# A change to a kernel

A Trainium2 kernel in Tile. Each change is traced through the code before it is run; then its result is given, and at the end why.

## The inputs

From the reference program:

~~~python
D_MODEL = 1024
BATCH = 1
SEQ = 1024
DEPTH = 1
N_META = 16
SSM_WIDTH = D_MODEL // 2
SSM_GROUP = 16
SSM_GROUPS = SSM_WIDTH // SSM_GROUP
SSM_STATE = 64
MLSTM_WIDTH = D_MODEL // 2
MLSTM_HEADS = 4
MLSTM_HEAD_DIM = MLSTM_WIDTH // MLSTM_HEADS
MLSTM_CHUNK = 64
QK_CONV = 4
FFN_DIM = 2816
FFN_CONV = 3
NORM_EPS = 1e-6
PAD_LOG_INPUT_GATE = -1e4
IN_WIDTHS = (SSM_WIDTH, MLSTM_WIDTH, MLSTM_WIDTH, MLSTM_WIDTH, MLSTM_WIDTH, MLSTM_HEADS, MLSTM_HEADS, D_MODEL, D_MODEL)
IN_SPLITS = tuple(int(s) for s in np.cumsum(IN_WIDTHS)[:-1])
N_IN = int(sum(IN_WIDTHS))
HEAD_DIM = 64
D_MIX = D_MODEL
RWKV_WIDTH = D_MIX // 2
ATTN_WIDTH = D_MIX - RWKV_WIDTH
RWKV_HEADS = RWKV_WIDTH // HEAD_DIM
ATTN_HEADS = ATTN_WIDTH // HEAD_DIM
W_LORA = max(32, int(round(1.8 * RWKV_WIDTH ** 0.5 / 32)) * 32)
A_LORA = max(32, int(round(1.8 * RWKV_WIDTH ** 0.5 / 32)) * 32)
G_LORA = max(32, int(round(0.6 * RWKV_WIDTH ** 0.8 / 32)) * 32)
ATTN_COLS = 3 * ATTN_WIDTH
def setup_inputs(seed=0):
    out = dict(first_inputs(seed))
    for name, value in second_inputs(seed + 1).items():
        if name != "x":
            out[name + "_2"] = value
    return out
def setup_inputs(seed=0):
    import zlib
    import numpy as np
    out = dict(_drawn_inputs(seed))
    spreads = {}
    factors = {}
    for name, (base, spread) in spreads.items():
        noise = np.random.default_rng([zlib.crc32(name.encode()), seed]).standard_normal(out[name].shape)
        drawn = base * np.exp(spread * noise) if base else spread * noise
        out[name] = jnp.asarray(drawn.astype(out[name].dtype))
    for name, factor in factors.items():
        out[name] = (out[name] * factor).astype(out[name].dtype)
    return out
~~~

## The kernel

This version passes the check below. Parts that the changes do not touch are left out, as marked.

~~~python
import math
from contextlib import ExitStack, contextmanager
import concourse.bass as bass
import concourse.tile as tile
from concourse import mybir
from concourse._compat import with_exitstack
F32 = mybir.dt.float32
F32R = mybir.dt.float32r
I32 = mybir.dt.int32
AF = mybir.ActivationFunctionType
ALU = mybir.AluOpType
AX = mybir.AxisListType
PSUM = bass.MemoryType.PSUM
DRAM = bass.MemoryType.DRAM
P = 128
# ... lines 16 to 19 left out
T2 = 1024
NCK = 130
FF = 2816
NF = 22
EPS = 1e-6
# ... lines 25 to 29 left out
NT = 256
NC = NT // 32
# ... lines 32 to 42 left out
class Build:
    def __init__(self, ctx, tc, I, out, dbg=None):
        self.tc, self.nc, self.I, self.out, self.dbg = tc, tc.nc, I, out, dbg or {}
        self.const = ctx.enter_context(tc.tile_pool(name="const", bufs=1))
        self.glob = ctx.enter_context(tc.tile_pool(name="glob", bufs=1))
        self.tags = {"XHa": (self.glob, 4), "XHb": (self.glob, 4), "XLa": (self.glob, 4), "XLb": (self.glob, 4), "R": (self.glob, 1), "T": (self.glob, 3)}
        self.wp = ctx.enter_context(tc.tile_pool(name="wp", bufs=2))
# ... lines 50 to 58 left out
    def region(self, name, **tags):
        pool = lambda n, b: self.tc.tile_pool(name=n, bufs=b, reuse_waits="tile")
        with pool(name, 1) as p, pool(name + "s", 2) as q, pool(name + "c", 1) as c:
            old = dict(self.tags), self.sm, self.const
            self.sm, self.const = q, c
            self.tags.update({t: (p, n) for t, n in tags.items()})
            yield
            self.tags, self.sm, self.const = old
    @contextmanager
    def then(self, outer, first, tags, second):
        with self.region(outer, Y=8), ExitStack() as a, ExitStack() as b:
# ... lines 70 to 76 left out
        self.pp = ctx.enter_context(self.tc.tile_pool(name="ps", bufs=1, space=PSUM))
        self.use, self.nq = {}, 0
    def bank(self, shape, use):
        tag = self.use.get(use, use)
        return self.pp.tile(shape, F32, tag=tag, name=self.nm("p" + use), bufs=NMM if tag == "m" else 1)
    def slot(self, shape, dtype=F32, name="s", tag="S"):
        if tag in self.turn:
            self.turn[tag] ^= 1
            tag += "ab"[self.turn[tag]]
        pool, n = self.tags[tag]
        return pool.tile(shape, dtype, tag=tag, name=self.nm(name), bufs=n)
# ... lines 88 to 98 left out
    def small(self, shape, dtype=F32, tag="t", bufs=None):
        return self.sm.tile(shape, dtype, tag=tag, name=self.nm(tag), bufs=bufs)
# ... lines 101 to 107 left out
    def dram(self, shape, name="d"):
        n = self.nm(name)
        return self.dr.tile(shape, F32, tag=n, name=n)
    def dump(self, name, ap, view=None):
        if name in self.dbg:
            o = self.dbg[name]
            self.nc.sync.dma_start(out=view(o) if view else o, in_=ap)
    def dma(self, out, in_):
        self.nc.sync.dma_start(out=out, in_=in_)
    def store(self, out, in_):
        self.nc.scalar.dma_start(out=out, in_=in_)
    def tt(self, o, a, b, op, eng=None):
        (eng or self.nc.vector).tensor_tensor(out=o, in0=a, in1=b, op=op)
    def ts(self, o, a, s1, op0, s2=None, op1=None, eng=None):
        kw = {} if op1 is None else {"op1": op1}
        (eng or self.nc.vector).tensor_scalar(out=o, in0=a, scalar1=s1, scalar2=s2, op0=op0, **kw)
    def stt(self, o, a, s, b, op0, op1):
        self.nc.vector.scalar_tensor_tensor(out=o, in0=a, scalar=s, in1=b, op0=op0, op1=op1)
    def act(self, o, a, f, **kw):
        self.nc.scalar.activation(o, a, f, **kw)
# ... lines 128 to 137 left out
        self.tt(lo, src, hi.bitcast(F32), ALU.subtract, eng=lo_eng)
# ... lines 139 to 141 left out
        raw = self.wp.tile([P, kt, m], F32, tag="wraw", name=self.nm("wraw"))
# ... lines 143 to 154 left out
        nc.tensor.matmul(ps, a[0], b[0], start=start, stop=False, **kw)
        nc.tensor.matmul(ps, a[0], b[1], start=False, stop=False, **kw)
        nc.tensor.matmul(ps, a[1], b[0], start=False, stop=stop, **kw)
# ... lines 158 to 167 left out
        self.ident = self.cst([P, P], name="ident")
# ... lines 169 to 171 left out
        self.ones = self.cst([P, P], name="ones")
# ... lines 173 to 202 left out
        def flush():
            nonlocal group, rows
            if not group:
                return
            st = self.wp.tile([P, P], F32, tag="wraw", name=self.nm("pst"))
            if rows < P:
                nc.gpsimd.memset(st, 0.0)
            r = 0
            for _, src, n in group:
                self.dma(out=st[r:r + n, :], in_=src)
                r += n
            ps = self.q_ps([P, P])
            nc.tensor.transpose(ps, st, self.ident)
            t = self.cst([P, rows], name="par")
            nc.vector.tensor_copy(t, ps[:, :rows])
            r = 0
            for name, _, n in group:
                res[name] = t[:, r:r + n]
                r += n
            group, rows = [], 0
# ... lines 223 to 241 left out
    def rstd(self, ps, w, n, out=None):
        nc = self.nc
        nb, bw = self.blocks(w)
# ... lines 245 to 256 left out
    def square_acc(self, acc, src, j, a, b, scale=1.0):
# ... lines 258 to 263 left out
    def square_sum(self, ps, src, start, stop, scale=1.0):
        n = src.shape[1]
        sq = self.small([P, 264], tag="sqs", bufs=3)[:, :n] if n <= 264 else self.small([P, 512], tag="sq", bufs=self.nsq)[:, :n]
        self.act(sq, src, AF.Square, scale=scale)
        self.add_sums(ps, sq, start, stop)
    def rstd_chunk(self, out, acc, a, b, n):
        ps = self.sums_ps()
        self.add_sums(ps, acc[:, a:b], True, True)
        self.rstd(ps, b - a, n, out[:, a:b])
    def load_x(self):
# ... lines 274 to 283 left out
        for g in range(3):
            toks = TOK[3 * g:3 * g + 3]
            g0, g1 = toks[0][0], toks[-1][1]
            for k in range(KD):
# ... lines 288 to 296 left out
                else:
                    sq = self.small([P, 512], tag="sq", bufs=self.nsq)[:, :g1 - g0]
# ... lines 299 to 336 left out
        self.tt(a, ib, rhi.unsqueeze(2).to_broadcast(sh), ALU.mult, eng=g)
        self.tt(b, ib, rlo.unsqueeze(2).to_broadcast(sh), ALU.mult, eng=g)
        self.tt(t, a, b, ALU.add, eng=g)
# ... lines 340 to 343 left out
        self.tt(a, a, b, ALU.add, eng=g)
        self.ts(a, a, 3.1415925, ALU.min, -3.1415925, ALU.max, eng=g)
        self.act(sin, a, AF.Sin, scale=sgn[:, 0:1])
        self.stt(a, a, -1.0, a, ALU.mult, ALU.max)
        self.act(cos, a, AF.Sin, scale=-1.0, bias=self.hpi[:, 0:1])
    def ssm_params(self):
        nc, I, g = self.nc, self.I, self.nc.gpsimd
        G = 32
# ... lines 352 to 355 left out
        st = self.slot([32, 2, 2, 64], name="lst", tag="T")
# ... lines 357 to 359 left out
        ps = self.q_ps([P, 2, G])
# ... lines 361 to 366 left out
        self.dma(out=dt, in_=I["ssm_log_dt"].to_broadcast([P, G]))
        self.exp_small(dt, dt, [P, G])
        r, la, th, nr, ni, zr, zi, den, t0 = self.pack([G] * 9, "sp", "T")
# ... lines 370 to 374 left out
        ais, ain, _ = (v9(t) for t in pk[1])
# ... lines 376 to 422 left out
        self.tt(self.bb, b1, zrb, ALU.mult, eng=g)
        self.tt(bt, b2, zib, ALU.mult, eng=g)
        self.tt(self.bb, self.bb, bt, ALU.add, eng=g)
        self.tt(self.bb2, b2, zrb, ALU.mult, eng=g)
        self.tt(bt, b1, zib, ALU.mult, eng=g)
        self.tt(self.bb2, self.bb2, bt, ALU.subtract, eng=g)
# ... lines 429 to 495 left out
    def ssm_in(self, j):
        nc = self.nc
        w = self.wcol(self.I["w_in"][0], j * P, P, self.par["g_mix_pre"])
        us = self.slot([P, 8, NCK], name="us", tag="T")
# ... lines 500 to 505 left out
        self.dma(out=du, in_=us)
        return du
    def ssm_batch(self, j, du):
# ... lines 509 to 525 left out
        self.tt(sw, sw, sin, ALU.mult, eng=g)
        self.tt(z, z, sw, ALU.add, eng=g)
# ... lines 528 to 533 left out
        self.tt(sw, sw, sin, ALU.mult, eng=g)
# ... lines 535 to 544 left out
        dy = self.dram([P, 8, NCK], "dy")
        self.dma(out=dy, in_=sw)
# ... lines 547 to 563 left out
        self.dma(out=dst[:, F0:], in_=t[:, F0:])
# ... lines 565 to 574 left out
    def rsqrt_small(self, y, x, t):
        self.ts(y.bitcast(I32), x.bitcast(I32), -0.5, ALU.mult, 1597463007.0, ALU.add)
        for _ in range(3):
            self.tt(t, y, y, ALU.mult)
            self.stt(t, t, -0.5, x, ALU.mult, ALU.mult)
            self.stt(y, t, 1.5, y, ALU.add, ALU.mult)
# ... lines 581 to 584 left out
        ps = self.q_ps([P, 9, 2])
# ... lines 586 to 616 left out
    def gate_math(self):
# ... lines 618 to 624 left out
        self.dma(out=bg, in_=self.I["b_gates"].to_broadcast([P, 8]))
# ... lines 626 to 643 left out
        ps = self.q_ps([P, 2, n])
# ... lines 645 to 649 left out
        pt = self.q_ps([n, P])
# ... lines 651 to 667 left out
        pb = self.q_ps([P, 2, n])
# ... lines 669 to 678 left out
        self.dma(out=dm.rearrange("n h t -> (n h) t"), in_=mr)
# ... lines 680 to 685 left out
        self.act(floor, floor, AF.Exp, scale=-1.0)
# ... lines 687 to 703 left out
        self.act(th, c, AF.Tanh, scale=0.5 / s)
        self.stt(c, th, 1.0, c, ALU.add, ALU.mult)
        self.dma(out=dst, in_=c)
    def mlstm_head(self, h):
        nc, g = self.nc, self.g
        qT, kT = (self.slot([P, T1], name="qk", tag="U") for _ in range(2))
        self.dma(out=qT, in_=self.dq[0, h])
        self.dma(out=kT, in_=self.dq[1, h])
        mb = self.slot([P, T1], name="mb", tag="T")
        self.dma(out=mb[:, :16], in_=g["dm"][0:1, h, 0:16].to_broadcast([P, 16]))
        self.dma(out=mb[:, 16:].rearrange("p (n t) -> p n t", t=P),
                 in_=g["dm"][1:, h, :].unsqueeze(0).to_broadcast([P, 8, P]))
        pT = self.slot([P, T1], name="pT")
# ... lines 717 to 723 left out
        self.tt(qs, qs, qT, ALU.mult, eng=nc.gpsimd)
# ... lines 725 to 742 left out
        ss, r, f, t0 = (self.small([P, 9], tag=t) for t in ("ss", "rr", "ff", "t0"))
# ... lines 744 to 746 left out
        for i, (a, b) in enumerate(TOK):
# ... lines 748 to 753 left out
            sq = self.small([P, 512], tag="sq", bufs=self.nsq)
# ... lines 755 to 764 left out
        for q, (x0, x1) in enumerate(((0, 5), (5, 9))):
            den = hv[q][:, :, 128]
# ... lines 767 to 777 left out
        self.dma(out=to[:, F0:], in_=self.dq[2, h][:, F0:])
# ... lines 779 to 831 left out
    def rows(self, weights, rhs, ch, acc, sink, scale, apart, between={}):
        tot = {}
        def one(j, w, ch):
            def f(ci, a, b, ps):
                src = sink(j, a, b, ps)
                if j < KD - 2:
                    self.square_acc(acc, src, j, a, b, scale)
                    return
                if a not in tot:
                    tot[a] = self.sums_ps()
                    self.add_sums(tot[a], acc[:, a:b], True, False)
                self.square_sum(tot[a], src, False, j == KD - 1, scale)
# ... lines 844 to 856 left out
    def mix_out(self, mg, leave):
# ... lines 858 to 875 left out
        def update(a, b, rp, xrs, tag):
            tot = self.sums_ps()
            for j0, xr in zip((0, 4), xrs):
                sq = self.slot([P, 4, 258], name="sq4", tag=tag)[:, :, :b - a]
# ... lines 880 to 890 left out
        def step(i):
            update(*CHF[i], rp[i], residual(*CHF[i], "U", "U"), "T")
            fx.early(CHF[i][0] - F0, CHF[i][1] - F0)
        late = []
# ... lines 895 to 906 left out
    def unit(self, fx, src, c0, dst, fine=False):
        nc, n, pool = self.nc, fx.n, self.nc.gpsimd
        r1 = self.wp.tile([P, 4, 2 * P], F32, tag="wraw", name=self.nm("wra"))
# ... lines 910 to 919 left out
        def piece(a, eng=None):
# ... lines 921 to 924 left out
        self.tt(s1, a21, a22, ALU.add, eng=pool)
        self.tt(s2, s1, a11, ALU.subtract, eng=pool)
        w["s2"] = piece(s2)
        w["s1"] = piece(s1)
        self.tt(a21, a11, a21, ALU.subtract, eng=pool)
        w["s3"] = piece(a21)
        self.tt(a12, a12, s2, ALU.subtract, eng=pool)
        w["s4"] = piece(a12)
        w["a22"] = piece(a22, pool)
        ch = [(0, 256), (256, n)] if fine or n > 512 else [(0, n)]
        acc = {}
        def prod(bank, wn, xn, start=False, stop=True):
# ... lines 937 to 968 left out
        self.nb = 0
# ... lines 970 to 991 left out
    def down(self, hid, w_down, y, last, each=None, after=None, between=None):
# ... lines 993 to 999 left out
            raw = self.wp.tile([P, KD, P], F32, tag="wraw", name=self.nm("wd")) if f % 2 else self.slot([P, KD, P], name="wd", tag="RW")
# ... lines 1001 to 1003 left out
        for f in range(0, NF, 2):
            fs = [load(f), load(f + 1)]
# ... lines 1006 to 1021 left out
    def ffn1(self, fx):
        nc, I, par = self.nc, self.I, self.par
# ... lines 1024 to 1063 left out
    def scales(self):
        par = self.par
# ... lines 1066 to 1074 left out
        self.dma(out=self.mixl, in_=self.I["rwkv_shift_mix_2"][:, 1664:1696].rearrange("o p -> p o"))
# ... lines 1076 to 1103 left out
        self.dma(out=raw, in_=self.I["g_lora_up_2"][0])
# ... lines 1105 to 1133 left out
        self.dma(out=self.dlora[:P], in_=l1)
        l2 = self.shifted(1664, 32, self.mixl[:, 0:1])
        self.act(l2, l2, AF.Tanh, scale=0.5)
        self.dma(out=self.dlora[P:], in_=l2)
# ... lines 1138 to 1140 left out
        self.dma(out=raw, in_=self.dlora[:64, NT * part:NT * part + NT])
# ... lines 1142 to 1168 left out
    def rwkv_unit(self, u, sl):
        nc, v, pool, par = self.nc, self.nc.vector, self.nc.gpsimd, self.par
        part, g = u // 2, u % 2
        t0 = NT * part
        ch = lambda t: t.rearrange("p q (c t) -> p q c t", t=32)
        V, tw, cs, sq, rn = (self.slot([P, 2, NT], name="pr", tag="V") for _ in range(5))
# ... lines 1175 to 1180 left out
        for q, kk, R, K, ta, col in pairs:
            self.dma(out=K, in_=src[1, q].rearrange("p (c t) -> p c t", t=32))
        for q, kk, R, K, ta, col in pairs:
            self.dma(out=R, in_=src[0, q].rearrange("p (c t) -> p c t", t=32))
        self.dma(out=V, in_=src[2].rearrange("q p t -> p q t"))
        for q, kk, R, K, ta, col in pairs:
# ... lines 1187 to 1197 left out
        self.act(tw, cs, AF.Exp, scale=rate)
        self.act(cs, cs, AF.Exp, scale=-rate)
        for e in range(2):
            v.tensor_copy(wd[:, :, :, e], W[64 * e:64 * e + 64, :, :, 31])
        for q, kk, R, K, ta, col in pairs:
            self.ts(kk, K, col("k_k"), ALU.mult)
            self.act(ch(sq)[:, q], kk, AF.Square)
        ps = self.q_ps([P, 2, NT])
        nc.tensor.matmul(ps, self.blk, sq, start=True, stop=True)
        self.ts(rn, ps, 1e-24, ALU.max)
        self.act(sq, rn, AF.Ln)
        self.act(sq, sq, AF.Exp, scale=-0.5)
        self.stt(rn, rn, -0.5, sq, ALU.mult, ALU.mult)
        self.tt(rn, rn, sq, ALU.mult, eng=pool)
        self.stt(rn, rn, 1.5, sq, ALU.add, ALU.mult)
        for q, kk, R, K, ta, col in pairs:
            self.tt(kk, kk, ch(rn)[:, q], ALU.mult)
        x = ch(rn)
        for q, kk, R, K, ta, col in pairs:
# ... lines 1217 to 1219 left out
        for q, kk, R, K, ta, col in pairs:
            self.stt(x[:, q], R, col("r_k"), K, ALU.mult, ALU.mult)
        ps = self.q_ps([P, 2, NT])
        nc.tensor.matmul(ps, self.blk, rn, start=True, stop=True)
# ... lines 1224 to 1226 left out
        flat = lambda t: t.rearrange("p c i t -> p c (i t)")
        for q, kk, R, K, ta, col in pairs:
# ... lines 1229 to 1232 left out
            for e in range(2):
                r = slice(64 * e, 64 * e + 64)
                nc.scalar.copy(LT[2 * q + e][:64], WK[q][r])
# ... lines 1236 to 1238 left out
            for e in range(2):
                r = slice(64 * e, 64 * e + 64)
                self.tt(flat(LT[2 * q + e][64:]), ps[r],
                        self.mk[r].rearrange("p i t -> p (i t)").unsqueeze(1).to_broadcast([64, NC, 64]), ALU.mult)
        dm = self.dram([NC, 4, 32, 32], "dm")
        for h in range(4):
            self.dma(out=dm[:, h].rearrange("c s t -> s c t"), in_=LT[h][96:, :, 0, :])
        M = self.slot([P, 32, 32], name="M", tag="U")
        for i in range(4):
            self.dma(out=M[32 * i:32 * i + 32], in_=dm.rearrange("c h s t -> (c h) s t"))
        Z = self.small([P, 8, 32], tag="Z", bufs=2)
        pool.memset(Z, 0.0)
        for i in range(4):
            pool.memset(Z.rearrange("p k t -> p (k t)")[32 * i:32 * i + 32, i:256:36], -0.5)
# ... lines 1253 to 1259 stand in the diff
        for i in range(4):
            self.dma(out=dz.rearrange("c h (k i) t -> i (c h) k t", i=4)[i], in_=Z[32 * i:32 * i + 32])
        if u < 2:
            return LT, KH, dz, wd
        dl = self.dram([3, 2, P, NC, 2, 32], "dl")
# ... lines 1265 to 1267 left out
    def halves(self, whole, half, one):
# ... lines 1269 to 1271 left out
        return [self.slot([P, NC, 2, 32], name="op", tag=half) for _ in range(2)]
    def rwkv_load(self, u, unit):
        LT, KH, dz, wd = unit
        if u > 1:
            dl, ops = LT, []
            for i in range(3):
                t = self.slot([P, 2, NC, 2, 32], name="op", tag=("XLb" if u % 4 > 1 else "Y") if i < 2 else "XHb" if u < 6 else "K")
# ... lines 1279 to 1285 stand in the diff
        return LT, KH, XT, wd
    def rwkv_state(self, g, c):
        st = self.rstate.setdefault(g, {})
        if c not in st and c < T2 // 32:
            st[c] = self.small([P, 4, 64], tag=f"ST{g}", bufs=3)
            self.dma(out=st[c][64:96], in_=self.dvn[32 * c:32 * c + 32, 2 * g:2 * g + 2, :].rearrange(
                "t q (e v) -> t (q e) v", e=2))
            if c == 0:
                self.nc.gpsimd.memset(st[c][:64], 0.0)
        return st.get(c)
    def rwkv_chain(self, groups, parts):
        nc = self.nc
        todo = [(part, c) for part in parts for c in range(NC)]
        ops, kbs, yv = {}, {}, {}
        def load(part):
            for g in groups:
                ops[g, part] = self.rwkv_load(2 * part + g, self.units[2 * part + g])
# ... lines 1303 to 1305 left out
        def keys(i):
            part, c = todo[i]
            for g in groups:
                KH, pw = ops[g, part][1], views(g)[4]
                for q in range(2):
                    nc.tensor.matmul(pw[:, 2 * q:2 * q + 2].rearrange("p e v -> p (e v)"),
                                     KH[q][:, c].rearrange("p i t -> p (i t)"), self.ident, start=True, stop=True,
# ... lines 1313 to 1319 stand in the diff
        yield
        keep(0)
        yield
        for i, (part, c) in enumerate(todo):
            cg = NC * part + c
            a, ya = 32 * (c // 2), 32 * (c % 4)
            if c == 1 and part < parts[-1]:
                load(part + 1)
            S, nxt, us = {}, {}, {}
            for g in groups:
                pu, LT = views(g)[2], ops[g, part][0]
                for d in range(2):
                    self.rwkv_state(g, cg + d)
                S[g], nxt[g] = self.rwkv_state(g, cg), self.rwkv_state(g, cg + 1)
                for h in range(4):
# ... lines 1335 to 1341 stand in the diff
                XT, pa = ops[g, part][2], views(g)[1]
                for h in range(4):
                    nc.tensor.matmul(pa[:, h], XT[a:a + 32, c % 2, h], us[g][a:a + 32, h], start=True, stop=True,
                                     tile_position=(a, 64))
            yield
            for g in groups:
                nc.vector.tensor_copy(S[g][96:], views(g)[1])
            yield
            for g in groups:
                LT, (pn, _, _, py, _) = ops[g, part][0], views(g)
                for h in range(4):
                    if nxt[g] is not None:
                        nc.tensor.matmul(pn[:, h], kbs[g][:, h], S[g][:, h], start=True, stop=True, tile_position=(0, 0))
# ... lines 1355 to 1357 left out
            if i + 1 < len(todo):
                keys(i + 1)
            yield
            for g in groups:
                pn, _, _, py, _ = views(g)
                if nxt[g] is not None:
# ... lines 1364 to 1370 stand in the diff
                if c % 2:
                    nc.scalar.copy(yv[g][ya - 32:ya + 32], views(g)[3].rearrange("p (q e) v -> p q (e v)", q=2))
                if c % 4 == 3:
                    t0 = NT * part + 128 * (c // 4)
                    self.dma(out=self.dyn[t0:t0 + P, 2 * g:2 * g + 2, :], in_=yv[g])
                    for h in range(4):
                        self.dump("ywkv", yv[g][:, h // 2, 64 * (h % 2):64 * (h % 2) + 64], lambda o: o[t0:t0 + P, 4 * g + h])
# ... lines 1378 to 1384 stand in the diff
        self.units = []
        for u in range(NU):
            if u == 1:
# ... lines 1388 to 1390 left out
            self.units.append(self.rwkv_unit(u, sl))
        with self.tc.high_priority():
            for g in range(2):
                for _ in self.rwkv_chain([g], [0]):
                    pass
    def rwkv_out(self, g, part):
        nc, par, pool = self.nc, self.par, self.nc.gpsimd
# ... lines 1398 to 1408 stand in the diff
        yield
        s, m, r, t = (self.small([P, n], tag=f"gn{i}", bufs=1) for i in range(4))
        nc.vector.tensor_reduce(out=s, in_=y, axis=AX.X, op=ALU.add)
# ... lines 1412 to 1418 stand in the diff
        self.ts(m, s, 1.0 / 64.0, ALU.mult, 64e-5, ALU.add)
        yield
        self.rsqrt_small(r, m, t)
        self.tt(y, y, r.unsqueeze(2).to_broadcast([P, n, 64]), ALU.mult, eng=pool)
        yield
        for q in range(2):
            j = 2 * g + q
            yield
            ps = self.bank([P, nb, P], "t")
            for i in range(nb):
                nc.tensor.transpose(ps[:, i, :], yn[:, i, q], self.ident)
            yield
            b = bons[q][:, 0]
            self.stt(b, ps.rearrange("p i t -> p (i t)"), par["ln_x_w"][:, j:j + 1], b, ALU.mult, ALU.add)
            self.stt(b, b, par["ln_x_b"][:, j:j + 1], bons[q][:, 1], ALU.add, ALU.mult)
            self.dma(out=self.dy[j][:, t0:t0 + NT], in_=b)
            self.dump("yr", b, lambda o: o[j][:, t0:t0 + NT])
    def attn_in(self):
        self.dqkv = self.dram([3, 4, P, T2], "dqkv")
        for i in range(3):
            for j in range(4):
                w = self.wcol(self.I["w_in_2"][0], 1696 + 512 * i + j * P, P, self.par["mix_norm_gain"])
                t = self.slot([P, T2], name="at", tag="T")
# ... lines 1442 to 1445 left out
    def rotary_tables(self):
        nc, pool = self.nc, self.nc.gpsimd
        ii = self.small([P, 4], I32, tag="ii", bufs=1)
        ff = self.small([P, 5], tag="ff", bufs=1)
# ... lines 1450 to 1455 left out
        self.ts(ff[:, 0:1], ff[:, 0:1], -math.log(500000.0) / 8.0, ALU.mult)
        self.exp_small(ff[:, 3:4], ff[:, 0:1], [P, 1], "Y")
# ... lines 1458 to 1485 left out
    def distance_mask(self, pattern, base, cm):
# ... lines 1487 to 1504 left out
        for n in (2, 3):
            self.ts(e, c, float(n), ALU.is_equal, 8.0 * math.log(n), ALU.mult)
            self.tt(m, m, e, ALU.add)
        return m
    def attn_tiles(self):
        pool = self.nc.gpsimd
        self.kl, self.qm = ([self.slot([P, T2], F32R, n, "XHa") for _ in range(2)] for n in ("kl", "qm"))
        self.vx = [self.slot([P, 8, 2, 65], name="vx", tag="XLa") for _ in range(2)]
        for e in range(2):
# ... lines 1514 to 1519 stand in the diff
        r = slice(64 * e, 64 * e + 64)
        kl, qm = self.kl[e], self.qm[e]
        qq, kk = self.slot([P, T2], F32R, "qq", "whi"), self.slot([P, T2], F32R, "kk", "wlo")
        hd[h] = qq, kk
        for i, t in ((0, qq), (1, kk)):
# ... lines 1525 to 1527 left out
            nc.scalar.copy(t, raw)
            if i == 0:
                self.tt(qq[64:], raw[64:], qq[64:].bitcast(F32), ALU.subtract, eng=pool)
                nc.scalar.copy(qm[:64], raw[:64])
            else:
                self.tt(kl[:64], raw[:64], kk[:64].bitcast(F32), ALU.subtract, eng=pool)
            yield None
        yield None
        mx = self.small([P, 9], tag="mx", bufs=2)
        for i in range(8):
            w = (i + 1) * P
            nch = 1 if w <= 512 else 2
            for n in range(nch):
# ... lines 1541 to 1543 left out
                qs = slice(i * P, i * P + P)
                nc.tensor.matmul(ps, qq[:, qs], kk[:, a:bb], start=True, stop=False)
                nc.tensor.matmul(ps, qm[:64, qs], kl[:64, a:bb], start=False, stop=True)
                def later(ps=ps, i=i, n=n, nch=nch, a=a, b=b):
                    nc.vector.tensor_tensor_reduce(
                        out=ps[:, :b - a], in0=ps[:, :b - a], in1=self.mask[:, (7 - i) * P + a:(7 - i) * P + b], scale=1.0,
                        scalar=mx[:, 8:9] if n else -3.0e38, op0=ALU.add, op1=ALU.max,
                        accum_out=mx[:, i:i + 1] if n == nch - 1 else mx[:, 8:9])
                yield later
        pt = self.bank([8, P], "t")
        nc.tensor.transpose(pt, mx[:, :8], self.ident)
        def later():
            mh = self.small([8, 2, P], F32R, tag="mh", bufs=1)
            self.act(mh[:, 0], pt, AF.Copy, scale=-1.0)
            self.stt(mh[:, 1], pt, -1.0, mh[:, 0].bitcast(F32), ALU.mult, ALU.subtract)
            self.dma(out=self.dmx[h].rearrange("r i t -> i r t"), in_=mh.bitcast(F32))
            self.dma(out=qm[64:66].bitcast(F32), in_=self.dmx[h].rearrange("r i t -> r (i t)"))
        yield later
    def attn_values(self, j):
        vT = self.slot([P, T2], name="vT", tag="wraw")
        self.dma(out=vT, in_=self.dqkv[2, j])
        yield
        for h in range(2):
            ps = self.bank([P, 4, P], "t")
            for i in range(4):
                b = 4 * h + i
# ... lines 1570 to 1603 stand in the diff
        pieces = [(h, ch, k) for h in range(8) for ch in range(2) for k in range(4 * ch + 4)]
        chain = self.rwkv_chain([0, 1], [1, 2, 3])
        maxes = lambda h: self.attn_max(h // 2, h % 2, hd)
        def span(ch, k):
            a, b = max(512 * ch, k * P), 512 * ch + 512
            return a, min(a, b - 256), b
        def score(h, ch, k):
            kl, qm, (qq, kk) = self.kl[h % 2], self.qm[h % 2], hd[h]
            a, aa, b = span(ch, k)
            ps = self.mm_ps([P, b - aa])
            ks = slice(k * P, k * P + P)
# ... lines 1615 to 1617 left out
        def masked(h, ch, k, ps):
            a, aa, b = span(ch, k)
            if k % 2 == 0:
                self.pT2 = self.slot([P, T2], name="pT", tag="T")
            pT = self.pT2[:, 512 * (k % 2):512 * (k % 2) + b - a]
            self.tt(pT, ps[:, a - aa:], self.maskT[:, a - k * P:b - k * P], ALU.add)
            return pT
# ... lines 1625 to 1645 stand in the diff
                late.append(f)
        def flush():
            while late:
                late.pop(0)()
        engines = {mybir.EngineType.PE, mybir.EngineType.DVE, mybir.EngineType.Activation}
        with self.tc.manual_schedule(engines=engines):
            for _ in self.attn_values(0):
                pass
            for f in maxes(0):
                if f:
                    f()
            ps, pT, n, mx = score(*pieces[0]), None, 0, None
            for p in range(len(pieces) + 1):
                h, s = p // 12, p % 12
                live = p < len(pieces)
                hop = p >= CHAIN
                if s == 0:
                    mx = maxes(h + 1) if h < 7 else None
                if s == 5 and h % 2 and h < 7:
                    side.append(self.attn_values(h // 2 + 1))
                if hop:
                    next(chain, None)
                if s != 9:
                    step(mx)
                was, ps = ps, score(*pieces[p + 1]) if p + 1 < len(pieces) else None
                w = masked(*pieces[p], was) if live else None
                if hop:
                    next(chain, None)
                    n += 1
                if live:
                    self.act(w, w, AF.Exp, scale=0.125)
                flush()
                if pT is not None:
                    gather(*pieces[p - 1], pT)
                pT = w
                if 3 <= s < 9:
                    step(mx)
                for part in range(4):
                    if n == 24 * part + 2 + (part > 0):
                        side += [self.rwkv_out(g, part) for g in range(2)]
                if side:
                    for _ in range(2):
                        if side and next(side[0], side) is side:
                            side.pop(0)
                flush()
            rest = list(side)
            while True:
                a = next(chain, chain) is chain
                a &= next(chain, chain) is chain
                if a:
                    break
                n += 1
                for g in rest:
                    next(g, None)
            for g in rest + [self.rwkv_out(g, 3) for g in range(2)]:
                for _ in g:
                    pass
    def mix_out2(self, leave):
        nc, n = self.nc, T2 // 2
        ys = []
        for j in range(KD):
            raw = self.slot([P, T2], name="yr", tag="YR")
            self.dma(out=raw, in_=self.dy[j])
            ys.append(self.split(raw, [P, T2], "ys", tag=("V", "XH" if j < 4 else "XL")))
        acc = self.slot([P, T2], name="acc", tag="R")
        self.dx3 = self.dram([KD, P, T2], "dx3")
        x = []
        for j in range(KD):
            x.append(self.slot([P, T2], name="xr", tag="Y"))
# ... lines 1715 to 1721 left out
        most = lambda ch, *a: self.rows(weights, ys, ch, acc, sink, 1.0, *a)
        fx = Halves(self, x, n, self.par["ffn_norm_gain"])
        ch = [(a, a + 256) for a in range(0, T2, 256)]
        rs = most(ch[:2], False)
        def step(i):
            fx.scale(*ch[i], rs[i])
            fx.early(*ch[i])
# ... lines 1729 to 1735 left out
    def ffn2(self, fx):
        nc, I, par = self.nc, self.I, self.par
# ... lines 1738 to 1748 left out
        def after(a, b):
            for i in range(a // P, b // P):
                o = self.slot([P, D], name="o", tag="XE")
                ss, m, r, t = (self.small([P, 2], tag=f"fn{i}", bufs=2) for i in range(4))
# ... lines 1753 to 1768 left out
class Halves:
    def __init__(self, B, x, n, gain):
        self.B, self.x, self.n, self.gain, self.op, self.tmp = B, x, n, gain, {}, None
    def scale(self, a, b, rs):
# ... lines 1773 to 1802 left out
    def back(self):
        n = self.n
        for k in range(4):
            self.put("x22", k, ("XE", "R", "Y", "Y")[k], self.x[2 * k + 1][:, n:2 * n], 0, n)
            self.put("t3", k, "Y" if k else "XE", self.t3[k][:, :n], 0, n)
            self.put("t4", k, "Y" if k else "XE", self.t4[k][:, :n], 0, n, self.B.nc.gpsimd)
def block1(B, leave):
    B.load_x()
    B.x = list(zip(B.xh, B.xl))
# ... lines 1812 to 1814 left out
    dy = [B.ssm_batch(j, du[j]) for j in range(4)]
# ... lines 1816 to 1819 left out
    ya = B.ssm_glu([B.ssm_out(j, dy[j]) for j in range(4)])
    yb = [B.mlstm_head(h) for h in range(4)]
    mg = B.merge_b(B.merge_a(ya), yb)
    return B.mix_out(mg, leave)
def block2(B):
# ... lines 1825 to 1831 stand in the diff
        B.lora_in()
        B.out_gate()
        B.rkv(0)
        B.rotary_tables()
# ... lines 1836 to 1841 left out
    with B.then("y2", "m2", dict(V=8, YR=6), "f2") as leave:
        B.ffn2(B.mix_out2(leave))
def emit(tc, I, out, dbg=None):
    with ExitStack() as ctx:
        B = Build(ctx, tc, I, out, dbg)
        B.constants()
        B.psum(ctx)
        B.par = B.params([
# ... lines 1850 to 1897 left out
~~~

## The check

Each version is built for the chip and then run in the instruction-level simulator with its race detector on. The run must end, and the outputs must be finite and agree with the reference within bounds. A version can fail by a data race, a semaphore race, a deadlock, NaN or inf, wrong values, a read of memory that it has not written, or a refusal by the build. The simulator fills memory that was never written with NaN and refuses most reads of bytes that still belong to an earlier tile. Tile gives a tile its slot at its first write; tiles of one tag take their slots in the order in which the code first writes them, while other ready work may be reordered; a deadlock over slots is found when the kernel is built.

## Change 1, to the kernel above

~~~diff
--- before.py
+++ after.py
@@ -1253,7 +1253,7 @@
         for s in range(31):
             k = s // 4 + 1
             n = [P, k, 31 - s]
-            t = self.small([P, 256], tag="fs", bufs=2)[:, :k * (31 - s)].rearrange("p (i t) -> p i t", i=k)
+            t = self.small([P, 256], tag="fs", bufs=1)[:, :k * (31 - s)].rearrange("p (i t) -> p i t", i=k)
             self.tt(t, Z[:, :k, s:s + 1].to_broadcast(n), M[:, s:s + 1, s + 1:].to_broadcast(n), ALU.mult, eng=pool)
             self.tt(Z[:, :k, s + 1:], Z[:, :k, s + 1:], t, ALU.subtract, eng=pool)
         dz = self.dram([NC, 4, 32, 32], "dz")
@@ -1279,7 +1279,7 @@
                 self.dma(out=t.rearrange("p h c i t -> p h (c i t)"), in_=dl[i].rearrange("h p c i t -> p h (c i t)"))
                 ops += [t[:, 0], t[:, 1]]
             LT, KH = ops[:4], ops[4:]
-        XT = self.small([P, 2, 4, 32], tag="XT", bufs=3)
+        XT = self.small([P, 2, 4, 32], tag="XT", bufs=4)
         for a in range(4):
             self.dma(out=XT[32 * a:32 * a + 32].rearrange("s k h t -> s (k h) t"),
                      in_=dz[2 * a:2 * a + 2].rearrange("k h s t -> s (k h) t"))
@@ -1313,7 +1313,7 @@
                                      tile_position=(0, 64))
         def keep(i):
             for g in groups:
-                kbs[g] = self.kb[(2 * todo[i][1] + g) % 4]
+                kbs[g] = self.kb[g]
                 nc.scalar.copy(kbs[g][64:], views(g)[4])
         load(parts[0])
         keys(0)
@@ -1335,7 +1335,7 @@
                     nc.tensor.matmul(pu[:, h], LT[h][:96, c, 0, :], S[g][:96, h], start=True, stop=True, tile_position=(0, 96))
             yield
             for g in groups:
-                us[g] = self.small([P, 4, 64], tag=f"us{g}", bufs=2)
+                us[g] = self.small([P, 4, 64], tag=f"us{g}", bufs=1)
                 nc.scalar.copy(us[g][a:a + 32], views(g)[2])
             yield
             for g in groups:
@@ -1364,7 +1364,7 @@
                     self.tt(nxt[g][:64].rearrange("p (q e) v -> p q e v", q=2), pn.rearrange("p (q e) v -> p q e v", q=2),
                             ops[g, part][3][:, :, c].unsqueeze(3).to_broadcast([64, 2, 2, 64]), ALU.mult)
                 if c % 4 == 0:
-                    yv[g] = self.small([P, 2, P], tag=f"yv{g}", bufs=2)
+                    yv[g] = self.small([P, 2, P], tag=f"yv{g}", bufs=1)
             if i + 1 < len(todo):
                 keep(i + 1)
             for g in groups:
@@ -1378,7 +1378,7 @@
                 self.rstate[g].pop(cg)
             yield
     def rwkv(self):
-        self.kb = [self.small([P, 4, 64], tag="kb", bufs=4) for _ in range(4)]
+        self.kb = [self.small([P, 4, 64], tag="kb", bufs=2) for _ in range(2)]
         for t in self.kb:
             self.nc.gpsimd.tensor_copy(t[:64], self.ident[:64, :64].unsqueeze(1).to_broadcast([64, 4, 64]))
         self.cps = [self.bank([P, 2, 4, 64], f"c{g}") for g in range(2)]
@@ -1398,11 +1398,11 @@
         t0 = NT * part
         nb = NT // P
         n = 4 * nb
-        yn = self.slot([P, nb, 2, P], name="yn", tag="V")
+        yn = self.slot([P, nb, 2, P], name="yn", tag="N")
         self.dma(out=yn, in_=self.dyn[t0:t0 + NT, 2 * g:2 * g + 2, :].rearrange("(t p) q v -> p t q v", p=P))
         bons = []
         for q in range(2):
-            bons.append(self.slot([P, 2, NT], name="bon", tag="V"))
+            bons.append(self.slot([P, 2, NT], name="bon", tag="N"))
             self.dma(out=bons[q], in_=self.dbon[2 * g + q, :, :, t0:t0 + NT])
         y = yn.rearrange("p t q (e v) -> p (t q e) v", v=64)
         yield
@@ -1412,7 +1412,7 @@
         self.ts(m, s, 1.0 / 64.0, ALU.mult)
         self.tt(y, y, m.unsqueeze(2).to_broadcast([P, n, 64]), ALU.subtract)
         yield
-        sq = self.slot([P, n, 64], name="sq", tag="V")
+        sq = self.slot([P, n, 64], name="sq", tag="N")
         self.act(sq, y, AF.Square)
         yield
         nc.vector.tensor_reduce(out=s, in_=sq, axis=AX.X, op=ALU.add)
@@ -1514,6 +1514,12 @@
             self.ts(self.kl[e][64:66], self.ones[64:66, 0:1].to_broadcast([2, T2]), 1.0, ALU.mult, eng=pool)
             pool.memset(self.vx[e][:, :, :, 64:], 1.0)
         self.dmx = self.dram([8, 2, 8, P], "dmx")
+        self.dfac = self.dram([4, 16, P], "dfac")
+        self.gat = self.small([64, 8], tag="gat", bufs=1)
+        self.dma(out=self.gat, in_=self.I["attn_norm_gain_2"][0].rearrange("(h d) -> d h", d=64))
+        self.wsq = self.small([P, 1], tag="wsq", bufs=1)
+        pool.memset(self.wsq, 1.0)
+        pool.memset(self.wsq[64:65], 8.0 * math.sqrt(EPS))
     def attn_max(self, j, e, hd):
         nc, pool = self.nc, self.nc.gpsimd
         h = 2 * j + e
@@ -1570,34 +1576,32 @@
                 self.nc.tensor.transpose(ps[:, i, :], vT[:, b * P:b * P + P], self.ident)
             yield
             self.nc.scalar.copy(self.vx[j % 2][:, 4 * h:4 * h + 4, :, :64], ps.rearrange("p i (e v) -> p i e v", e=2))
-    def attn_norm(self, j, on, st):
-        nc, pool = self.nc, self.nc.gpsimd
-        ss, den = st[:, 1], st[:, 0]
-        sq = self.slot([P, 8, 2, 64], name="sqa", tag="R")
-        self.act(sq, on, AF.Square)
-        f, t = (self.small([P, 8, 2], tag=n, bufs=2) for n in ("af", "at"))
-        self.tt(den, den, den, ALU.mult)
-        self.ts(den, den, 64.0 * EPS, ALU.mult)
+    def attn_norm(self, j, e, ch, sq, on, st):
+        nc = self.nc
         yield
-        nc.vector.tensor_reduce(out=ss, in_=sq, axis=AX.X, op=ALU.add)
-        self.tt(ss, ss, den, ALU.add)
-        self.ts(ss, ss, 1.0 / 64.0, ALU.mult)
+        ps = self.bank([P, 4], "t")
+        for i in range(4):
+            nc.tensor.matmul(ps[:, i:i + 1], sq[:65, i * P:i * P + P], self.ones[:65, 0:1], start=i == 0, stop=i == 3)
         yield
-        self.rsqrt_small(f, ss, t)
-        self.tt(on, on, f.unsqueeze(3).to_broadcast([P, 8, 2, 64]), ALU.mult, eng=pool)
+        self.ts(st[:, 0, e, 4 * ch:4 * ch + 4], ps, 1.0 / 64.0, ALU.mult)
+        if not (e and ch):
+            return
         yield
+        flat = lambda i: st[:, i].rearrange("p e b -> p (e b)")
+        self.rsqrt_small(flat(1), flat(0), flat(2))
         yield
-        y = self.slot([P, T2], name="yat", tag="R")
-        g = self.par["attn_norm_gain"][:, j:j + 1]
-        for ch in range(2):
-            pb = self.bank([P, 4, P], "t")
-            for i in range(4):
-                nc.tensor.transpose(pb[:, i], on[:, 4 * ch + i].rearrange("p e v -> p (e v)"), self.ident)
-            yield
-            self.act(y[:, 512 * ch:512 * ch + 512], pb.rearrange("p i t -> p (i t)"), AF.Copy, scale=g)
-            yield
-        self.dump("yattn", y, lambda o: o[j])
-        self.dma(out=self.dy[4 + j], in_=y)
+        pt = self.bank([16, P], "t")
+        nc.tensor.transpose(pt, flat(1), self.ident)
+        yield
+        f = self.small([16, P], tag="af", bufs=1)
+        nc.scalar.copy(f, pt)
+        self.dma(out=self.dfac[j], in_=f)
+        fb = self.slot([P, T2], name="fb", tag="R")
+        for i in range(2):
+            self.dma(out=fb[64 * i:64 * i + 64], in_=self.dfac[j, 8 * i:8 * i + 8].rearrange("b t -> (b t)").unsqueeze(0).to_broadcast([64, T2]))
+        self.tt(on, on, fb, ALU.mult, eng=nc.gpsimd)
+        self.dump("yattn", on, lambda o: o[j])
+        self.dma(out=self.dy[4 + j], in_=on)
     def attn(self):
         nc = self.nc
         hd, side, late = {}, [], []
@@ -1625,21 +1629,20 @@
         def gather(h, ch, k, pT):
             j, e = h // 2, h % 2
             a, _, b = span(ch, k)
+            o = 512 * ch
             if k == 0:
-                self.po = self.bank([P, 4, 65], "a")
+                self.po = self.bank([65, 512], "a")
             if (ch, k, e) == (0, 0, 0):
-                self.on = self.slot([P, 8, 2, 64], name="on", tag="XLa"), self.small([P, 2, 8, 2], tag="as", bufs=2)
+                self.on = self.slot([P, T2], name="on", tag="XLa"), self.small([P, 3, 2, 8], tag="as", bufs=2)
             last = b // P - 1
-            for i in range(a // P, b // P):
-                nc.tensor.matmul(self.po[:, i - 4 * ch], pT[:, i * P - a:i * P - a + P], self.vx[j % 2][:, k, e],
-                                 start=k == 0 and i == 4 * ch, stop=k == last)
+            nc.tensor.matmul(self.po[:, a - o:], self.vx[j % 2][:, k, e], pT, start=k == 0, stop=k == last,
+                             skip_group_check=True)
             if k == last:
                 on, st = self.on
-                bs = slice(4 * ch, 4 * ch + 4)
-                nc.scalar.copy(on[:, bs, e], self.po[:, :, :64])
-                nc.scalar.copy(st[:, 0, bs, e:e + 1], self.po[:, :, 64:])
-                if ch and e:
-                    side.append(self.attn_norm(j, on, st))
+                self.act(on[64 * e:64 * e + 64, o:o + 512], self.po[:64], AF.Copy, scale=self.gat[:, h:h + 1])
+                sq = self.slot([65, 512], name="sqa", tag="Q")
+                self.act(sq, self.po, AF.Square, scale=self.wsq[:65])
+                side.append(self.attn_norm(j, e, ch, sq, on, st))
         def step(g):
             f = next(g, None) if g else None
             if f:
@@ -1825,7 +1828,7 @@
     B.rstate = {}
     B.nsq = 2
     B.dy = B.dram([KD, P, T2], "dy2")
-    with B.region("b2m", Y=4, K=2, L=3, V=12, U=1):
+    with B.region("b2m", Y=4, K=2, L=3, V=10, U=1, N=4, Q=1):
         B.use = {t: f"x{i}" for i, t in enumerate(("q", "t", "a", "c0", "c1"))}
         B.constants2()
         B.lora_weights()
~~~

### Trace

1. Hunks in order.
 - `fs`: 2 slots to 1. `XT`: 3 to 4.
 - `keep` uses `self.kb[g]`; `kb`: four tiles to two.
 - `us{g}` and `yv{g}`: 2 slots to 1.
 - `rwkv_out`: `yn`, both `bon` and `sq` move from tag V to a new tag N.
 - `attn_tiles`: new `dfac`, `gat` [64,8], `wsq` [128,1].
 - `attn_norm`: rewritten per (j, e, ch), with a PE sum, a transpose, a DRAM bounce and a broadcast `fb` on tag R.
 - `gather`: `po` becomes [65,512], `on` becomes [P,T2], and `sqa` sits on a new tag Q.
 - Region: V 12 to 10, N=4, Q=1.

2. `fs`. Trip s writes `t`, and the subtract reads it. Trip 1 writes the slot after that subtract, on the same engine and with Tile's release between. Trip 30 is the same, so only overlap is lost. `XT` with 4 slots holds two groups of two parts.

3. `kb`. In trip i PE reads `kbs[g]` in the `pn` matmul; `keep(i + 1)` comes later and rewrites rows 64 and up on ACT. Tile orders that write after the PE reads. Rows 0 to 63 keep the identity, written for both tiles in `rwkv`.

4. `us`, `yv`. `us[g]` is written at rows a:a+32 and read at the same rows before the next trip's tile. `yv` is first written at c=1 (rows 0:64), then at c=3 (rows 64:128), then stored. The next tile's first write is at c=5, after that store in the code. One slot is enough for each.

5. `po`. Its width is 512 fp32, 2 KiB, exactly one bank. For ch=1, k=0 gives a=512, so `start` covers all columns; k=5 gives a=640 and accumulates in columns 128 on. `last` is 3 or 7, as the piece counts 4 and 8 require. Shapes match: `vx` [128,65] against `pT` [128, b-a].

6. Arithmetic. Row 64 of `po` is the denominator. Its scale `8.0 * math.sqrt(EPS)` squares to 64·EPS·den², and the sum over 65 rows times 1/64 equals the old `ss`. All 65 rows of `wsq` are written by memsets before use. The four one-column matmuls start only at i=0; by the Trainium skill's PSUM page the later columns find their bits clear and overwrite. `st[:,0]` is filled by four norm calls before the last one reads it. `gat[:, h]` puts the gain on rows d. `dfac[j]` row order (e b) matches `8 * i`. The values look right.

7. Tag N. One `rwkv_out` needs yn, bon, bon, sq: four slots. The side queue runs only `side[0]`, so within the main loop they go one after another. The tail advances all of `rest` in lockstep, which would need more than four if two were unstarted; whether that occurs depends on `CHAIN`, which is left out.

8. Tag Q, one slot. `sqa` is written in `gather` at k==last; its reader is the PE matmul after the first `yield` of `attn_norm`, so it is issued at that generator's second call. Calls come two per p, in queue order. Writes fall at s=4 and at s=0 of the next head: gaps of 8 and 4 trips. Question: can a second write be coded before the first tile's matmul? With an empty queue the matmul is issued in the same p, which closes that case.

9. With `rwkv_out` queued. Its yields number 5 plus 2 per q, 9 in all, so 10 calls; two of them take 20 calls, 10 trips. A norm queued behind waits that long. They are appended at n = 2, 27, 51, that is p = CHAIN+1, CHAIN+26, CHAIN+50.
 Example with CHAIN=22, p0=23: calls run p=23 to 32. The write at p=24 queues its norm, whose matmul is issued at p=33. The next `sqa` write is at p=28, before it.
 Example p0=24: the norm queued at p=24 is the last of its j, 6 calls (p=24 to 26). The `rwkv_out` pair runs 27 to 36, the norm of p=28 issues its matmul at 37, and the next write is at 36.

10. Does that order close a cycle? PE, DVE and Activation are in `manual_schedule`, so each keeps code order. At p=28 ACT's Square waits for Q's only slot, which is released after the matmul coded at p=33. PE must first pass `gather` at p=29, whose new `po` (tag "a", one buffer by `bank`) waits for release of the old `po`, read by that same blocked Square. ACT waits for PE and PE waits for ACT: a cycle over slots.

11. Which `CHAIN` avoids it? If the delayed matmul falls in the same p as the next write, nothing on PE between them needs the Square, and the cycle stays open. For p0=28: the norm queued at 28 takes 3 calls, the pair ends in the first call of p=39, the norm of p=36 issues its matmul at p=40, and the write is also at p=40. So p0 of residues 4, 5, 12, 13 mod 24 slip through; with the residues of the three appends, CHAIN = 27 or 35 would do, while 22, 23, 24 do not. The line giving `CHAIN` is left out. Chain length is 2 + 24·6 = 146 yields, about 73 hops; to finish within the 97 trips needs `CHAIN` at most about 24, but nothing printed requires that.

12. Space. N adds four 2 KiB slots, Q adds 2 KiB, XT 1 KiB. V gives back 4 KiB, `kb` 2, `us` 2, `yv` 2, `fs` 1. The net is near zero, with a few hundred bytes of small tiles added. The total cannot be formed. `rwkv_unit` shows five V tiles; the rest of its V use is left out.

13. Weighing. Values, initialisation and operands close. The fault met first would be the single Q slot: for most values of `CHAIN` a norm waits behind 20 calls while the next `sqa` is coded first, and the one `po` bank closes the cycle at build time. A few values escape. The forecast is a deadlock over slots, with real doubt because `CHAIN` is not printed.

Verdict before the run: it deadlocks (chance of passing: 36 in 100).

### Result

The version deadlocked.

~~~text
DeadlockException: Deadlock detected!
Tile op_3137_21963 (needed by I-21964, InstDMACopy from kernel.py::116) is waiting for a slot of tag 'XLb' of pool 'glob' (bufs=4); all of that tag's slots are held by op_2945_20930, op_2946_20932, op_2949_20941, op_2950_20943.
Tile XT_3140_21969 (needed by I-21970, InstDMACopy from kernel.py::116) is waiting for a slot of tag 'XT' of pool 'b2ms' (bufs=4); all of that tag's slots are held by XT_2948_20936, XT_2952_20947, XT_2982_21094, XT_2986_21105.
Tile ST0_3062_21544 (needed by I-21545, InstDMACopy from kernel.py::116) is waiting for a slot of tag 'ST0' of pool 'b2ms' (bufs=3); all of that tag's slots are held by ST0_3007_21218, ST0_3025_21324, ST0_3045_21443.
Tile raw_3081_21658 (needed by I-21659, InstDMACopy from kernel.py::116) is waiting for a slot of tag 'wraw' of pool 'wp' (bufs=2); all of that tag's slots are held by raw_3074_21619, vT_3060_21537.
Tile ST1_3063_21550 (needed by I-21551, InstDMACopy from kernel.py::116) is waiting for a slot of tag 'ST1' of pool 'b2ms' (bufs=3); all of that tag's slots are held by ST1_3008_21224, ST1_3026_21330, ST1_3046_21449.
Tile sqa_3032_21352 (needed by I-21353, InstActivation from kernel.py::127) is waiting for a slot of tag 'Q' of pool 'b2m' (bufs=1); all of that tag's slots are held by sqa_3003_21207.
Tile pa_3037_21383 (needed by I-21384, InstMatmult from kernel.py::1638) is waiting for a slot of tag 'x2' of pool 'ps' (bufs=1); all of that tag's slots are held by pa_3013_21244.
If the tiles on a line above must be live at the same time, raise bufs= for their tag or give some of them another tag.
  line 1897, in kernel: with _tile.TileContext(nc, schedule_with_timeline_sim=True) as tc:
~~~

## Trying a fix

Step 10 found this cycle: `sqa_3032` waits for Q's one slot, held by `sqa_3003`, while `pa_3037` waits for the one `x2` buffer, held by `pa_3013`. One repair is to code the Q reader before the next `po`; summing inside `gather`, on bank "a", does so without more space.

~~~diff
--- before.py
+++ after.py
@@ -1577,14 +1577,6 @@
             yield
             self.nc.scalar.copy(self.vx[j % 2][:, 4 * h:4 * h + 4, :, :64], ps.rearrange("p i (e v) -> p i e v", e=2))
-    def attn_norm(self, j, e, ch, sq, on, st):
+    def attn_norm(self, j, on, st):
         nc = self.nc
-        yield
-        ps = self.bank([P, 4], "t")
-        for i in range(4):
-            nc.tensor.matmul(ps[:, i:i + 1], sq[:65, i * P:i * P + P], self.ones[:65, 0:1], start=i == 0, stop=i == 3)
-        yield
-        self.ts(st[:, 0, e, 4 * ch:4 * ch + 4], ps, 1.0 / 64.0, ALU.mult)
-        if not (e and ch):
-            return
         yield
         flat = lambda i: st[:, i].rearrange("p e b -> p (e b)")
@@ -1643,5 +1635,10 @@
                 sq = self.slot([65, 512], name="sqa", tag="Q")
                 self.act(sq, self.po, AF.Square, scale=self.wsq[:65])
-                side.append(self.attn_norm(j, e, ch, sq, on, st))
+                ps = self.bank([P, 4], "a")
+                for i in range(4):
+                    nc.tensor.matmul(ps[:, i:i + 1], sq[:65, i * P:i * P + P], self.ones[:65, 0:1], start=i == 0, stop=i == 3)
+                self.ts(st[:, 0, e, 4 * ch:4 * ch + 4], ps, 1.0 / 64.0, ALU.mult)
+                if ch and e:
+                    side.append(self.attn_norm(j, on, st))
         def step(g):
             f = next(g, None) if g else None
~~~

Both readers of `po` and the reader of `sqa` now stand in the same `gather`, and `ps` is read there too, so every release precedes the next `po` in code. The queue holds only one norm of four calls per j, which keeps its transpose and copy in one trip when it starts on an even call. No SBUF is added. The unformed space total, the unrun arithmetic and the bounds remain as risks. Chance of passing: 77 in 100.

The patched version passed the check.

The run bears out the cause, and the layout, arithmetic and bounds hold in the simulator; the patched version was not run on a chip. The patch leaves the slot counts of `XLb`, `XT`, `ST0`, `ST1` and `wraw` as they were, so the message's lines on those tags are no separate shortage. The patch cures the fault for the check. It gives up the overlap in which PE could go on before the Square had ended. In "starts on an even call", the calls are counted from zero: the norm must take a trip's first call.

## Why change 1 failed

In the fixed order of `manual_schedule`, a one-slot tile's reader must be coded before anything on its own engine that waits, directly or through another tile, for that tile's next write; the rule is slot release plus coded order, from the code and the message. Before the change, `sqa` was written and read inside `attn_norm`, one generator per j, and `gather` only copied `self.po` out, so the release of the bank did not itself need `sqa`'s slot.

On a chip. The build stops while the instructions are being ordered, so no program exists and nothing reaches a chip.

The trace in hindsight. The forecast was right. The cycle of step 10 decided it.

Step 9, "9 in all, so 10 calls": ten yields, eleven calls, because the hunk's closing `yield` is followed by another printed one. So "p=23 to 32" is 23 to 33, and the matmul comes at p=34, also in step 10; "27 to 36" is 27 to 37, the matmul at 38.

Step 11, "issues its matmul at p=40": p=41, behind the new `po`, so that case deadlocks. "CHAIN = 27 or 35 would do" is false: with 22 calls a pair appended at p=36 puts the matmul of the norm of p=40 at p=49, after the write at p=48. Residues 5 and 13 start the pair at the same call as 4 and 12, so none of the four slips through, and no value with the first two appends inside the loop escapes. Step 9's list of appends also omits n = 75, which the loop reaches when `CHAIN` is 22 or less. Step 13's "20 calls" are 22, and its "A few values escape" falls with step 11's.

Step 7's tail doubt and step 12's space total are answered for the patched kernel, which keeps the tail, N=4 and Q=1, and passes.

To carry over. When a tile's reader sits in a generator on a shared queue under a fixed engine order, count every yield of the jobs that can stand ahead of it and compare with the trips until the write that needs the tile's slot again.
